# A change to a kernel

A Trainium2 kernel in raw Bass. Each change is traced through the code before it is run; then its result is given, and at the end why.

## The inputs

From the reference program:

~~~python
D_MODEL = 2048
BATCH = 1
SEQ = 256
DEPTH = 1
DEC_BATCH = 8
DEC_SEQ = 4
PAST_LEN = 2048
PAGE_SIZE = 128
SSM_EXPAND = 2
D_INNER = SSM_EXPAND * D_MODEL
HEAD_DIM = 64
SSM_HEADS = D_INNER // HEAD_DIM
N_GROUPS = 8
HEADS_PER_GROUP = SSM_HEADS // N_GROUPS
D_STATE = 128
CONV_WIDTH = 4
CONV_DIM = D_INNER + 2 * N_GROUPS * D_STATE
CHUNK = 128
S5_WIDTH = D_MODEL
S5_GROUP = 16
S5_GROUPS = S5_WIDTH // S5_GROUP
S5_STATE = 64
D_FF = ((8 * D_MODEL // 3 + 255) // 256) * 256
EPS = 1e-6
OFF_XBC = D_INNER
OFF_DT = OFF_XBC + CONV_DIM
OFF_U = OFF_DT + SSM_HEADS
OFF_GA = OFF_U + S5_WIDTH
OFF_GB = OFF_GA + D_MODEL
IN_DIM = OFF_GB + D_MODEL
kernel_name = 'hybrid_ssd_s5_gated_decoder_step'
~~~

The reference program's inputs, by name, type and shape:

~~~text
x_prompt: float32 [1, 256, 2048]
x_sample: float32 [8, 4, 2048]
state_ssm: float32 [1, 8, 64, 64, 128]
state_conv: float32 [1, 8, 3, 6144]
state_s5_re: float32 [1, 8, 128, 64]
state_s5_im: float32 [1, 8, 128, 64]
norm_mix_pre: float32 [1, 2048]
norm_mix_post: float32 [1, 2048]
norm_ffn_pre: float32 [1, 2048]
norm_ffn_post: float32 [1, 2048]
w_in: float32 [1, 2048, 16448]
conv_w: float32 [1, 4, 6144]
conv_b: float32 [1, 6144]
dt_bias: float32 [1, 64]
a_log: float32 [1, 64]
d_ssm: float32 [1, 64]
norm_ssm: float32 [1, 4096]
w_ssm_out: float32 [1, 4096, 2048]
s5_lambda_re: float32 [1, 128, 64]
s5_lambda_im: float32 [1, 128, 64]
s5_log_dt: float32 [1, 128]
s5_b_re: float32 [1, 128, 64, 16]
s5_b_im: float32 [1, 128, 64, 16]
s5_c_re: float32 [1, 128, 16, 64]
s5_c_im: float32 [1, 128, 16, 64]
s5_d: float32 [1, 2048]
w_glu: float32 [1, 2048, 4096]
w_out: float32 [1, 2048, 2048]
w_ffn_up: float32 [1, 2048, 11264]
w_ffn_down: float32 [1, 5632, 2048]
~~~

## The kernel

This version passes the check below. Parts that the changes do not touch are left out, as marked.

~~~python
from contextlib import ExitStack
import numpy as np
import concourse.bass as bass
from concourse import mybir
F32 = mybir.dt.float32
F32R = mybir.dt.float32r
ALU = mybir.AluOpType
ACT = mybir.ActivationFunctionType
ds = bass.ds
P = 128
D_MODEL = 2048
SEQ = 256
DB = 8
DL = 4
T = SEQ + DB * DL
TOK = [(0, 128), (128, 128), (256, 32)]
D_INNER = 2 * D_MODEL
HD = 64
HEADS = D_INNER // HD
NG = 8
HG = HEADS // NG
NS = 128
CW = 4
CONV_DIM = D_INNER + 2 * NG * NS
S5G = 128
S5N = 64
S5C = 16
# ... lines 28 to 30 left out
OFF_B = OFF_XBC + D_INNER
# ... lines 32 to 35 left out
KT = D_MODEL // P
# ... lines 37 to 42 left out
PAIRS = S5G // 2
NK = T // DL
PB = 8
# ... lines 46 to 63 left out
U_ORDER = (0, 4, 1, 5, 2, 6, 3, 7)
# ... lines 65 to 70 left out
SCALE_ORDER = (0, 4, 1, 6, 5, 2, 3, 7)
IN0 = 12
SCAN0 = IN0 + 16
# ... lines 74 to 83 stand in the diff
    return {82: 6, 83: 7}.get(z, z - OUT0 - 15 if OUT0 + 15 <= z < OUT0 + 21 else -1)
SHARED = {
    'states_laid': ('ya_front', 64),
# ... lines 87 to 101 left out
    'mix_landed0': ('h0_landed0', 128), 'mix_landed1': ('h0_landed1', 128), 'mix_landed2': ('h0_landed2', 128),
    'mix_landed3': ('h0_landed3', 128),
    'skip_masked': ('cm_ready', 8), 'skip_added': ('read_copied', 8), 'finals_done': ('off2_ready', 8),
    'm_scaled': ('x_turned', 16), 'x1_scaled': ('xw_ready', 24), 'opening_copied': ('btok_ready', 8),
    'sums_ready': ('x_scales', 6), 'rms_tokens': ('acs_turned', 1), 'rstd_tokens': ('acs_copied', 2),
# ... lines 107 to 114 stand in the diff
         'dt_bias', 'a_log', 'd_ssm', 'norm_ssm', 'w_ssm_out', 's5_lambda',
         's5_b', 's5_c', 's5_d', 's5_skip', 'w_glu', 'w_out',
         'w_ffn_up', 'w_ffn_down']
OUTS = [('y', (P, KT, T)),
        ('ssm_prompt', (NG, NS, HG * HD)),
        ('ssm_sample', (NG, NS, DB, HG * HD)), ('conv_new', (P, NG, 6, 27)), ('s5_new', (P, 2, 9, PAIRS))]
# ... lines 121 to 132 left out
def build(nc, a, o):
    w_in = a['w_in'][0]
    w_ssm_out = a['w_ssm_out'][0]
    w_glu = a['w_glu'][0]
# ... lines 137 to 140 left out
    acs_dram = nc.dram_tensor("acs_scratch", (HEADS, T), F32, kind="Internal").ap()
    eac_dram = nc.dram_tensor("eac_scratch", (HEADS, T - P), F32, kind="Internal").ap()
    mix_dram = nc.dram_tensor("mix_scratch", (P, 3, KT, T), F32, kind="Internal").ap()
    outer_dram = nc.dram_tensor("outer_scratch", (DB * DL, 4, 512 + NS), F32, kind="Internal").ap()
    u_dram = nc.dram_tensor("u_scratch", (D_MODEL, DL * NK), F32, kind="Internal").ap()
    y5_dram = nc.dram_tensor("y5_scratch", (D_MODEL, DL * NK), F32, kind="Internal").ap()
    base = 16512
    top = nc.sbuf_usable_end
    used = {}
    def sb(name, shape, dt, at):
        n = 4
        for s in shape[1:]:
            n *= s
        end = (at + n + 31) // 32 * 32
        assert end <= top, (name, end, top)
        used[name] = (at, end)
        return nc.alloc_sbuf_tensor_at(name, list(shape), dt, offset=at), end
    at = base
    ident, at = sb("ident", [P, P], F32, at)
    ones, at = sb("ones", [P, P], F32, at)
    tri, at = sb("tri", [P, P], F32, at)
    btri, at = sb("btri", [32, 32], F32, at)
    bones, at = sb("bones", [32, 32], F32, at)
    bmask, at = sb("bmask", [32, DB], F32, at)
    hmask, at = sb("hmask", [P, DB], F32, at)
    eps1, at = sb("eps1", [P, 4], F32, at)
    cm, at = sb("cm", [P, DB, 32], F32, at)
    vec, at = sb("vec", [P, 64 + 48 + 192 + 48], F32, at)
    dcol, at = sb("dcol", [P, HEADS // 2], F32, at)
    sx2, at = sb("sx2", [P, 8], F32, at)
    tokv, at = sb("tokv", [P, 13, HEADS], F32, at)
    DT, DTA, ACS, DEC, CDEC = 0, 3, 6, 9, 12
    gtv, at = sb("gtv", [P, 13, HG], F32, at)
    gcv, at = sb("gcv", [P, 5, 6], F32, at)
    gnv, at = sb("gnv", [P, 2, 4], F32, at)
    rstd, at = sb("rstd", [P, T], F32, at)
    sst, at = sb("sst", [P, T], F32, at)
    raw, at = sb("raw", [P, RING, 1024], F32, at)
    ring_raw_at = used["raw"][0]
    w_hi, at = sb("w_hi", [P, RING, 1024], F32R, at)
    w_lo, at = sb("w_lo", [P, RING, 1024], F32R, at)
    h_at = at
    h_hi, at = sb("h_hi", [P, KT, T], F32R, at)
    h_lo, at = sb("h_lo", [P, KT, T], F32R, at)
    free_at = at
    N_PRE, N_POST, N_FPRE, N_FPOST, V_CB, V_CW, V_NS, V_D5 = 0, 16, 32, 48, 64, 112, 304, 336
    ya, at = sb("ya", [P, KT, T], F32, at)
    ya_end = at
    y_hi, at = sb("y_hi", [P, 4, T], F32R, at)
    y_lo, at = sb("y_lo", [P, 4, T], F32R, at)
    craw, at = sb("craw", [P, 2, XR + 1], F32, at)
    cacc, at = sb("cacc", [P, 2, XO], F32, at)
    hist, at = sb("hist", [P, 6, 24], F32, at)
    cnew, at = sb("cnew", [P, 6, 27], F32, at)
    xc, at = sb("xc", [P, 2, 6, T], F32, at)
    zs, at = sb("zs", [P, 2, 4, T], F32, at)
    ssd_at = at
    xdt, at = sb("xdt", [P, 3, 512], F32, at)
    xw, at = sb("xw", [P, 3, 512], F32, at)
    bdec, at = sb("bdec", [P, DB, HEADS], F32, at)
    btok, at = sb("btok", [P, 3, NS], F32, at)
    xwe, at = sb("xwe", [P, 512 + NS], F32R, at)
    bm, at = sb("bm", [P, 2, NS], F32R, at)
    xws, _ = sb("xws", [64, 512], F32R, used["xw"][0] + 2 * 2048)
    bst, _ = sb("bst", [64, NS], F32R, used["btok"][0] + 2 * 4 * NS)
    cbm, at = sb("cbm", [P, T], F32, at)
    abc, at = sb("abc", [P, HG, T], F32, at)
    ee, at = sb("ee", [P, 4, 160], F32, at)
    ht, at = sb("ht", [P, 512], F32, at)
    offe, at = sb("offe", [P, 512], F32, at)
    yb, at = sb("yb", [P, 4, T], F32, at)
    h0, at = sb("h0", [P, DB, 512], F32, at)
    bdx, _ = sb("bdx", [32, DB, HEADS], F32, used["yb"][0])
    cth = craw[:, :, 3:3 + XO]
    th = xdt[:, :, :].rearrange("p c n -> p (c n)")[:, 0:4 * T].rearrange("p (k t) -> p k t", k=4)
    at = ssd_at
    xnat, at = sb("xnat", [P, 3, D_MODEL], F32, at)
    vraw, at = sb("vraw", [P, 4, P], F32, at)
    rowv, at = sb("rowv", [P, 3, HEADS], F32, at)
    dw, at = sb("dw", [P, 7, 3 * HEADS], F32, at)
    sx, at = sb("sx", [P, 4], F32, at)
    dtT, at = sb("dtT", [HEADS, T], F32, at)
    acsT, at = sb("acsT", [HEADS, T], F32, at)
    eacT, at = sb("eacT", [HEADS, T - P], F32, at)
    x_sq, _ = sb("x_sq", [P, D_MODEL], F32, h_at)
    at = used["ya"][0]
    qc, at = sb("qc", [P, 2, PB, 64], F32, at)
    qc2, at = sb("qc2", [P, 2, PB, 64], F32, at)
    so5, at = sb("so5", [P, 2, 2, PB, 72], F32, at)
    pw5, at = sb("pw5", [P, 2, 4, P], F32, at)
    tm5, at = sb("tm5", [P, 2, 512], F32, at)
    en5, at = sb("en5", [P, 9, 2, PAIRS], F32, used["ya"][0] + 28672)
    assert at <= used["xc"][0]
    x_at = used["xc"][0]
    u2, _ = sb("u2", [P, PAIRS, NK], F32, x_at)
# ... lines 236 to 242 stand in the diff
    ct5, at = sb("ct5", [P, 2, PAIRS, S5C], F32, at)
    pq5, at = sb("pq5", [P, 2, DL - 1, PAIRS], F32, at)
    gth, _ = sb("gth", [P, 2, T], F32, used["tm5"][1])
    st5, at = sb("st5", [P, 72, 2, PAIRS], F32, top // 32 * 32 - 72 * 2 * PAIRS * 4)
    assert used["st5"][0] >= used["pq5"][1] and used["pq5"][1] >= used["abc"][0]
    assert used["gth"][1] <= used["en5"][0]
    assert used["st5"][0] + 64 * 2 * PAIRS * 4 >= used["h0"][0]
    pr5, at = sb("pr5", [P, 14, PAIRS], F32, used["craw"][0])
    assert at <= used["hist"][0]
    scr5, _ = sb("scr5", [P, 2, 2 * PAIRS], F32, used["cm"][0])
    rt5, _ = sb("rt5", [P, 2, P], F32, used["cm"][0])
    po5, at = sb("po5", [P, 2, DL, PAIRS], F32, used["tokv"][0])
    a4t, at = sb("a4t", [P, 2, 2, PAIRS], F32, at)
# ... lines 256 to 270 stand in the diff
    gl, at = sb("gl", [P, 2, 2, T], F32, at)
    mg_hi, at = sb("mg_hi", [P, KT, T], F32R, used["v_hi"][0] - 2 * KT * T * 4)
    mg_lo, at = sb("mg_lo", [P, KT, T], F32R, at)
    mW, at = sb("mW", [P, KT, T], F32, used["ya"][0])
    msq, at = sb("msq", [P, 2, T], F32, at)
    fo, at = sb("fo", [P, 4, 3, T], F32, at)
    assert at <= used["mg_hi"][0]
    x1F, _ = sb("x1F", [P, KT, T], F32, used["v_hi"][0])
    f_hi, at = sb("f_hi", [P, FT, T], F32R, free_at)
    f_lo, at = sb("f_lo", [P, FT, T], F32R, at)
    fg, at = sb("fg", [P, 2, 3, T], F32, at)
    fW, at = sb("fW", [P, KT, T], F32, h_at)
    xr, at = sb("xr", [P, KT, T], F32, at)
    assert at <= free_at
    fsq, at = sb("fsq", [P, 2, T], F32, used["tokv"][0])
    assert at <= used["tokv"][1]
    with ExitStack() as ctx:
        acc = [ctx.enter_context(nc.psum_tensor(f"acc{i}", [P, 512], F32)) for i in range(4)]
        side = [ctx.enter_context(nc.psum_tensor(f"side{i}", [P, 512], F32)) for i in range(4)]
        s0, s1, s2, s3 = side
# ... lines 291 to 294 left out
        def sem(name):
            name, _ = SHARED.get(name, (name, 0))
            if name not in sems:
                sems[name] = ctx.enter_context(nc.semaphore(name))
            return sems[name]
# ... lines 300 to 306 left out
        def reach(name, v):
            return sem(name), v + SHARED.get(name, (name, 0))[1]
        def wait(eng, name, v):
            if not isinstance(v, int) or v > 0:
                eng.wait_ge(*reach(name, v))
        def bc(ap, n, axis):
            ap = ap.unsqueeze(axis)
            shape = list(ap.shape)
            shape[axis] = n
            return ap.to_broadcast(shape)
        def front(i):
            return (s2, s3) if i % 2 == 0 else (s0, s1)
        def back(i):
# ... lines 320 to 330 left out
        block = ctx.enter_context(nc.Block())
        @block.sync
        def _(sp):
# ... lines 334 to 336 left out
            def load(c, q, slot, src, n=1024, two=False):
                if not isinstance(c, int) or c >= RING:
                    sp.wait_ge(lo_ready, c - (RING - 1))
                dst = raw[:, slot, 0:n]
                if two:
                    dst = dst.rearrange("p (t s n) -> p t s n", t=n // 256, s=2)
                    halves = [(dst[:, :, k, :], src[:, :, k, :]) for k in range(2)]
                else:
                    dst = dst.rearrange("p (t n) -> p t n", n=src.shape[-1])
# ... lines 346 to 348 left out
            def rows(w, kc):
# ... lines 350 to 356 left out
                sp.wait_ge(sem("conv_rows"), n * 6 + 6)
                sp.dma_start(o['conv_new'][:, n], cnew[:, :, :]).then_inc(sem("conv_stored"), 16)
            def acs_load(n, k):
                v = abc[:, 2 * k:2 * k + 2, :].rearrange("p h t -> p (h t)")
                src = acs_dram.rearrange("(g h) t -> g (h t)", g=NG)[ds(n, 1), 2 * k * T:(2 * k + 2) * T]
                sp.dma_start(v, src.to_broadcast([P, 2 * T])).then_inc(sem("acs_landed"), 16)
            def decay_load(n):
                src = eac_dram.rearrange("(g i h) t -> h g i t", g=NG, h=2)
# ... lines 365 to 442 left out
                sp.wait_ge(sem("heads_ready"), NG)
# ... lines 444 to 467 left out
                    sp.dma_start(dd5[:, :, :], a['s5_skip']).then_inc(sem("skip_landed"), 16)
# ... lines 469 to 480 left out
                    sp.wait_ge(sem("y5_product"), 16)
# ... lines 482 to 515 left out
            def down(k, i):
                r0, n = (i * 4, 4) if i < 8 else (32 + (i - 8) * 3, 3)
                src = w_down[r0 * P:(r0 + n) * P, :].rearrange("(t p) n -> p t n", p=P)[:, :, ds(k * 256, 256)]
# ... lines 519 to 539 left out
        def _(pool):
# ... lines 541 to 586 left out
                pool.wait_ge(sem("xws_ready"), g + 1)
# ... lines 588 to 600 left out
            z = sem("s5_zeros")
# ... lines 602 to 605 left out
            pool.dma_start(bb5[:, 1], a['s5_b'][:, 1]).then_inc(sem("b_landed"), 16)
# ... lines 607 to 609 left out
            pool.dma_start(ct5[:, 0], a['s5_c'][:, 0]).then_inc(sem("c_landed"), 16)
            pool.wait_ge(multiplied, C_TAIL + 2)
            pool.dma_start(ct5[:, 1], a['s5_c'][:, 1]).then_inc(sem("c_landed"), 16)
# ... lines 613 to 615 left out
            def u2_load(q):
# ... lines 617 to 619 left out
                wait(pool, "u2_landed", 128 * q)
                for e in range(2):
                    for j in range(4):
                        src = u_dram.rearrange("(x e c) (j k) -> e j c x k", e=2, c=S5C, j=4)[e, j][:, q * 16:(q + 1) * 16]
                        r = e * 64 + j * 16
                        pool.dma_start(u2[r:r + 16, q * 16:(q + 1) * 16, :], src).then_inc(sem("u2_landed"), 16)
# ... lines 626 to 628 left out
            pool.memset(tt5[:, 1:DL], 0.0).then_inc(z, 1)
            pool.wait_ge(z, 2)
            for k in range(1, DL):
                for e in range(2):
                    r, n = e * 64, 64 - 16 * k
                    pool.dma_start(tt5[r:r + n, k], gs5[r + 16 * k:r + 64]).then_inc(sem("responses_shifted"), 16)
            def y_store(q):
                pool.wait_ge(sem("s5_y_copied"), 4 * q + 4)
                wait(pool, "y5_stored", 128 * q)
# ... lines 638 to 644 stand in the diff
                wait(pool, "yt_landed", 64 * q)
                for h in range(2):
                    for i in range(2):
                        p0 = 4 * (2 * q + i)
                        src = y5_dram.rearrange("(p g x) t -> g p x t", g=2, x=2 * S5C)[h, p0:p0 + 4]
                        pool.dma_start(yt5[:, 4 * q + 2 * h + i, :], src).then_inc(sem("yt_landed"), 16)
# ... lines 651 to 662 left out
        def _(act):
            copy = lambda out, in_, **k: nc.scalar.activation(out, in_, ACT.Copy, **k)
            act.dma_start(vraw[0:16, 2, :], a['norm_mix_pre'][0].rearrange("(i p) -> i p", p=P)).then_inc(sem("pre_landed"), 16)
            def split(c, q, slot, n=1024):
# ... lines 667 to 669 left out
                copy(w_hi[:, slot, 0:n], raw[:, slot, 0:n]).then_inc(hi_ready, 1)
# ... lines 671 to 688 left out
            def conv_in(k, n, c_last, par):
# ... lines 690 to 693 left out
                src = acc_of(par, 8 + k // 2)[k % 2]
# ... lines 695 to 698 left out
                copy(row[:, :, 0:3], hist[:, k, :].rearrange("p (b t) -> p b t", t=3)).then_inc(sem("conv_in_ready"), 1)
                act.wait_ge(sem("conv_in_ready"), n * 6 + (k + 1))
# ... lines 701 to 704 left out
                act.wait_ge(sem("conv_tapped"), n * 18 + 3 * (k + 1))
# ... lines 706 to 731 left out
                        copy(xws[0:32, :], offe[0:32, :]).then_inc(sem("xws_rounded"), 1)
# ... lines 733 to 799 left out
            def u_copy(k, m):
# ... lines 801 to 805 left out
                if m == 1:
                    act.wait_ge(sem("u_ready"), 2 * k + 2)
                    g2, p0 = U_ORDER[k] // 4, U_ORDER[k] % 4 * 8
                    for h in range(2):
                        dst = u_dram.rearrange("(p g x) t -> g p x t", g=2, x=2 * S5C)[g2, p0 + 4 * h:p0 + 4 * h + 4]
# ... lines 811 to 820 left out
            def s5_parameters(t):
# ... lines 822 to 824 left out
                    act.wait_ge(sem("conv_rows"), 6 * NG)
# ... lines 826 to 833 left out
                if t == 35:
                    act.wait_ge(*reach("c_landed", 32))
                    copy(ct5[:, 1], ct5[:, 1], scale=-1.0).then_inc(sem("c_ready"), 1)
# ... lines 837 to 842 left out
            def gate(k):
                wait(act, "gate_stored", 16 * k)
# ... lines 845 to 849 left out
            def p_copy(i, k):
# ... lines 851 to 853 left out
                wait(act, "p_product", i * 2)
                copy(pw5[:, k, :, :], front(i)[k][:, :].rearrange("p (r m) -> p r m", m=P)).then_inc(sem("p_ready"), 1)
            def inputs_copy(i, part):
                act.wait_ge(sem("p_product"), i * 2 + (part + 1))
# ... lines 858 to 861 left out
                block = slice(i * PB, i * PB + PB)
                states = st5[:, 1:64, :, block].rearrange("p k c (r e) -> p e c r k", e=2)
                ends = en5[:, :, :, block].rearrange("p k c (r e) -> p e c r k", e=2)
                for e in range(2):
# ... lines 866 to 883 stand in the diff
                wait(act, "y5_product", i * 2 - 2)
# ... lines 885 to 893 stand in the diff
                    nc.scalar.activation(gsq[:, i % 2, :], yt5[:, i, :], ACT.Square).then_inc(sem("gelu_squared"), 1)
            def gelu_tanh(j):
                for i in (2 * j, 2 * j + 1):
                    act.wait_ge(*reach("gelu_arg", i + 1))
                    nc.scalar.activation(gar[:, i % 2, :], gar[:, i % 2, :], ACT.Tanh, scale=GELU_C * GELU_A).then_inc(sem("gelu_tanh"), 1)
            def v_round(j):
                act.wait_ge(sem("y5_product"), 16)
                act.wait_ge(*reach("s5_scanned", 1))
                for i in (2 * j, 2 * j + 1):
                    act.wait_ge(*reach("gelu_out", i + 1))
                    copy(v_hi[:, i, :], yt5[:, i, :]).then_inc(sem("v_rounded"), 1)
# ... lines 905 to 907 left out
            for z in range(SLOTS):
# ... lines 909 to 928 left out
                        if i == 7:
                            inputs_copy(i, 1)
                if z == OUT0 - 1:
# ... lines 932 to 947 stand in the diff
                    gelu_square(gelu_at(z))
                if v_at(z) >= 0:
                    v_round(v_at(z))
                if z == OUT0 + 15:
                    finals_store()
            gate(15)
            def glu(k, b):
# ... lines 955 to 957 left out
                wait(act, "merged", k - 1)
                nc.scalar.activation(gl[:, b, 0, :], acc[2 * ((129 + b) % 2) + 1][:, 0:T], ACT.Tanh, scale=0.25).then_inc(sem("glu_tanh"), 1)
                act.wait_ge(*reach("glu_summed", k + 1))
                copy(mg_hi[:, ds(k, 1), :].rearrange("p o t -> p (o t)"), gl[:, b, 1, :]).then_inc(sem("glu_rounded"), 1)
# ... lines 962 to 967 left out
            def squared(k, b, c_last, s_sq, s_sum, sq, base_og):
                for m in range(2):
# ... lines 970 to 973 left out
                    wait(act, s_sum, k * 2 + (m - 1))
# ... lines 975 to 982 left out
                copy(rstd[:, :], s0[:, 0:T]).then_inc(sem("rstd_copied"), 1)
# ... lines 984 to 1078 left out
        def _(dve):
# ... lines 1080 to 1113 left out
                dve.wait_ge(sem("conv_in_ready"), n * 6 + (k + 1))
# ... lines 1115 to 1117 left out
                dve.tensor_copy(cnew[:, k, 3:27].rearrange("p (b t) -> p b t", t=3), row[:, :, 4:7]).then_inc(sem("conv_rows"), 1)
# ... lines 1119 to 1121 left out
                        ALU.mult, ALU.add).then_inc(sem("conv_tapped"), 1)
                    dve.wait_ge(sem("conv_tapped"), n * 18 + (3 * k + j))
# ... lines 1124 to 1191 left out
                               ALU.mult).then_inc(sem("xdt_ready"), 1)
                    if t == 2:
                        dve.wait_ge(sem("xdt_ready"), g * 3 + 2)
# ... lines 1195 to 1203 left out
                           ALU.mult).then_inc(sem("xdt_ready"), 1)
                        dve.wait_ge(sem("xdt_ready"), g * 3 + 3)
# ... lines 1206 to 1208 left out
                        dve.wait_ge(sem("xws_rounded"), g + 1)
                        tt(xws[32:64, :], offe[0:32, :], xws[0:32, :].bitcast(F32), ALU.subtract).then_inc(sem("xws_ready"), 1)
# ... lines 1211 to 1221 left out
                        dve.wait_ge(sem("xws_ready"), g + 1)
# ... lines 1223 to 1295 left out
                            dve.tensor_copy(gtv[:, :, :], tokv[:, :, ds(n * HG, HG)]).then_inc(sem("heads_ready"), 1)
                            dve.wait_ge(sem("heads_ready"), n + 1)
# ... lines 1298 to 1383 left out
            def s5_parameters(t):
# ... lines 1385 to 1431 left out
                qr, qi = bc(pr(12), S5C, 2), bc(pr(13), S5C, 2)
# ... lines 1433 to 1453 left out
                return v[:, ds(i, 1), :].rearrange("p o t -> p (o t)")
            for t in range(28):
                outputs_added(t, 7, 1)
# ... lines 1457 to 1466 stand in the diff
                tt(v[1], x1, q1, ALU.mult).then_inc(sem(s + "_products"), 1)
                dve.wait_ge(*reach(s + "_products", i * 4 + (2 * part + 2)))
                dst = bd[:, part, :, :].rearrange("x p (j c) -> x p j c", j=DL)
                if n < DL:
                    dve.tensor_copy(dst[:, :, n, :], src[:, part, block, :])
                tt(dst[:, :, 0:n, :], v[0], v[1], op).then_inc(sem(s + "_matrices"), 1)
                dve.wait_ge(*reach(s + "_matrices", i * 2 + (part + 1)))
            def responses_copy(i):
                dve.wait_ge(*reach("r_product", i + 1))
                wait(dve, "g_product", i)
                dve.tensor_copy(rt5[:, 0, :], front(i)[0][:, 0:P])
# ... lines 1478 to 1484 stand in the diff
                    last = dve.tensor_copy(dst[r], src[r, :, :, e * S5C:(e + 1) * S5C])
                last.then_inc(sem("gs_ready"), 1)
            def q_matrices(i, part):
# ... lines 1488 to 1491 left out
                wait(dve, "r_product", i - 1)
                matrices(i, part, (qc, qc2)[i % 2], bb5, pq5, ALU.subtract, ALU.add, "q", n=DL - 1)
            def o_matrices(i, part):
# ... lines 1495 to 1509 stand in the diff
                dve.wait_ge(sem("scan_stepped"), n)
                tt(scr, bc(col(n), 2, 1), a4t[:, :, :, :], ALU.mult).then_inc(sem("scan_products"), 1)
            def scan_sums(n):
# ... lines 1513 to 1516 left out
            def skip_added():
                dve.wait_ge(*reach("skip_landed", 16))
                dve.wait_ge(sem("gs_ready"), 8)
                tt(gs5[:, :, :], gs5[:, :, :], dd5[:, :, :], ALU.add).then_inc(sem("skip_added"), 1)
# ... lines 1521 to 1529 left out
            def gelu_arg(j):
                for i in (2 * j, 2 * j + 1):
                    dve.wait_ge(*reach("gelu_squared", i + 1))
                    wait(dve, "gelu_out", i - 1)
                    stt(gar[:, i % 2, :], gsq[:, i % 2, :], 1 / GELU_A, yt5[:, i, :], ALU.add, ALU.mult).then_inc(sem("gelu_arg"), 1)
            def gelu_out(j):
                for i in (2 * j, 2 * j + 1):
                    dve.wait_ge(*reach("gelu_tanh", i + 1))
                    stt(yt5[:, i, :], gar[:, i % 2, :], 1.0, yt5[:, i, :], ALU.add, ALU.mult).then_inc(sem("gelu_out"), 1)
            def v_remainder(j):
                for i in (2 * j, 2 * j + 1):
                    dve.wait_ge(*reach("v_rounded", i + 1))
                    tt(v_lo[:, i, :], yt5[:, i, :], v_hi[:, i, :].bitcast(F32), ALU.subtract).then_inc(sem("v_ready"), 1)
            for z in range(SLOTS):
# ... lines 1544 to 1548 left out
                if z == SCAN0:
                    dve.wait_ge(sem("p_copied"), 32)
# ... lines 1551 to 1572 left out
                    q_matrices(i + 1, part)
                if i == 7:
                    o_matrices(0, part)
                if z == SCAN0 + 1:
# ... lines 1577 to 1588 stand in the diff
                    gelu_arg(gelu_at(z))
                if z in (OUT0 + 12, OUT0 + 13):
                    finals(z - OUT0 - 12)
                if z == OUT0 + 13:
# ... lines 1593 to 1595 left out
            def glu(k, b, q):
                for t in range(4):
                    splits(k, C_GLU, t)
                v, skip = gl[:, b % 2, 1, :], mixb[:, b, 0, :]
                dve.wait_ge(*reach(f"mix_landed{b}", 48 + q * 48))
                stt(skip, mixb[:, b, 1, :], 1.0, skip, ALU.add, ALU.mult).then_inc(sem("mix_gated"), 1)
                dve.wait_ge(*reach("mix_gated", k + 1))
                tt(skip, skip, rstd[:, :], ALU.mult).then_inc(sem("mix_normed"), 1)
# ... lines 1604 to 1607 left out
                stt(gb, gb, 1.0, v.rearrange("p (j k) -> p k j", j=DL), ALU.add, ALU.mult).then_inc(sem("glu_gated"), 1)
                dve.wait_ge(*reach("glu_gated", k + 1))
                dve.wait_ge(*reach("mix_normed", k + 1))
                stt(v, mixb[:, b, 2, :], 0.25, skip, ALU.mult, ALU.add).then_inc(sem("glu_summed"), 1)
                dve.wait_ge(*reach("glu_summed", k + 1))
                dve.wait_ge(*reach("glu_rounded", k + 1))
                tt(tile(mg_lo, k), v, tile(mg_hi, k).bitcast(F32), ALU.subtract).then_inc(sem("merged"), 1)
# ... lines 1615 to 1753 left out
            def y_add(i, n):
                dve.wait_ge(sem("y_scaled"), SCALE_ORDER.index(i // 2) + 1)
                v = fW[:, i:i + n, :]
                tt(v, v, xr[:, i:i + n, :], ALU.add).then_inc(sem("y_ready"), 1)
# ... lines 1758 to 1771 left out
        def _(pe):
# ... lines 1773 to 1856 left out
                        pe.wait_ge(sem("conv_in_ready"), g * 6 + (6 + 2 * (l - 9)))
# ... lines 1858 to 1865 left out
            def side_work(t, g, par, ssd, conv, part="both"):
                n = g + 1
                bT, cT = xc[:, par, 0, :], xc[:, par, 1, :]
                if ssd and part != "conv":
# ... lines 1870 to 1887 left out
                        pe.wait_ge(sem("xdt_ready"), g * 3 + 2)
# ... lines 1889 to 1900 left out
                        pe.wait_ge(sem("xdt_ready"), g * 3 + 3)
# ... lines 1902 to 1920 left out
                    if t in H0_PRODUCTS:
# ... lines 1922 to 1929 left out
                        for r in range(4):
                            rows = slice(32 * r, 32 * r + 32)
# ... lines 1932 to 1995 left out
            def responses(i):
                q = (qc, qc2)[i % 2]
                pe.wait_ge(sem("p_ready"), i * 2 + 2)
                for k in range(2):
                    for r in range(4):
                        for g2 in range(2):
                            rows = slice(64 * g2, 64 * g2 + 64)
                            pair = i * PB + 2 * r
# ... lines 2004 to 2007 left out
                last.then_inc(sem("r_product"), 1)
            def responses_turn(i):
                pe.wait_ge(*reach("r_copied", i + 1))
# ... lines 2011 to 2013 left out
            def inputs(i, part):
                if part == 0:
                    pe.wait_ge(*reach("u2_landed", 128 * (i // 2 + 1)))
                    pe.wait_ge(sem("p_ready"), i * 2 + 2)
                    wait(pe, "gs_ready", i)
                    wait(pe, "p_copied", i * 4)
                else:
                    pe.wait_ge(sem("gs_ready"), i + 1)
                for r in range(3) if part == 0 else (3,):
                    for k in range(2):
                        at_ = (2 * (r % 3) + k) * NK
                        for e in range(2):
                            rows = slice(64 * e, 64 * e + 64)
                            bank = back(i)[e] if part == 0 else front(i)[1 - e]
                            for g2 in range(2):
                                cols = slice(64 * g2, 64 * g2 + 64)
# ... lines 2030 to 2063 stand in the diff
                    if z % 2 == 0 and kt == 0:
                        if i > 0:
                            inputs(i - 1, 1)
                        q_turn(i)
                    if z % 2 == 0 and kt == 2:
                        responses(i)
                    if z % 2 == 1 and kt == 1:
                        responses_turn(i)
# ... lines 2072 to 2084 stand in the diff
                between = lambda kt: s5_piece(z, kt)
                if z < 8:
                    if z < 2:
                        pe.wait_ge(sem("u_ready"), 8 + 2 * z)
# ... lines 2089 to 2093 left out
                if z < GATE0:
                    k = 5 + (z - U_LATE) // 4
                    pair = (15 + k) % 2
# ... lines 2097 to 2100 left out
                else:
                    k = (z - GATE0) // 4
                    pair = (113 + k) % 2
# ... lines 2104 to 2108 left out
            def glu(k, b, ready=None):
                if isinstance(k, int) and k < 2:
                    pe.wait_ge(*reach("gate_tanh", 30 + 2 * k))
                wait(pe, "acc_freed", k - 1)
# ... lines 2113 to 2143 left out
            def rstd_spread(n):
# ... lines 2145 to 2147 left out
                last.then_inc(sem("rstd_spread"), 1)
# ... lines 2149 to 2274 left out
def kernel(**inputs):
# ... lines 2276 to 2279 left out
    given = {name: _np.asarray(inputs[name]) for name in NAMES if name in inputs}
    given['state_ssm'] = given['state_ssm'][0].reshape(DB, NG, HG * HD, NS)[list(SAMPLES)].transpose(1, 3, 0, 2)
    rows = given['state_conv'][0].reshape(DB * 3, CONV_DIM)
# ... lines 2283 to 2288 left out
    given['s5_lambda'] = _np.stack([by_pair(raw_['s5_lambda_re']), by_pair(raw_['s5_lambda_im']),
                                    by_pair(_np.repeat(raw_['s5_log_dt'][:, None], S5N, axis=1))], axis=1)
    given['s5_b'] = _np.stack([raw_[f's5_b_{k}'].reshape(2, PAIRS, S5N, S5C).transpose(0, 2, 1, 3).reshape(P, PAIRS, S5C)
                               for k in ('re', 'im')], axis=1)
    given['s5_c'] = _np.stack([raw_[f's5_c_{k}'].reshape(2, PAIRS, S5C, S5N).transpose(0, 3, 1, 2).reshape(P, PAIRS, S5C)
                               for k in ('re', 'im')], axis=1)
# ... lines 2295 to 2308 stand in the diff
        arrays[f"in_{name}_dram"] = x
        a[name] = nc.dram_tensor(f"in_{name}_dram", x.shape, mybir.dt.from_np(x.dtype), kind="ExternalInput").ap()
    for name, shape in OUTS:
# ... lines 2312 to 2315 left out
    rows = out['conv_new'].transpose(3, 1, 2, 0)
    rows = _np.concatenate([rows[:, :, 2:].reshape(27, D_INNER), rows[:, :, 0].reshape(27, NG * NS), rows[:, :, 1].reshape(27, NG * NS)], axis=1)
# ... lines 2318 to 2323 left out
~~~

## The check

Each version is built for the chip and then run in the instruction-level simulator with its race detector on. The run must end, and the outputs must be finite and agree with the reference within bounds. A version can fail by a data race, a semaphore race, a deadlock, NaN or inf, wrong values, a read of memory that it has not written, or a refusal by the build. The simulator fills memory that was never written with NaN and refuses most reads of bytes that still belong to an earlier tile.

## Change 1, to the kernel above

~~~diff
--- before.py
+++ after.py
@@ -74,10 +74,8 @@
 T0 = SCAN0 + 5
 OUT0 = SCAN0 + 31
 FIN0 = OUT0 + 17
-def out_slot(i):
-    return OUT0 + i + i // 2
-def out_block(z):
-    return {out_slot(i): i for i in range(8)}.get(z, -1)
+def out_pair(z):
+    return (z - OUT0 - 1) // 4 if z in (OUT0 + 1, OUT0 + 5, OUT0 + 9, OUT0 + 13) else -1
 def gelu_at(z):
     return {70: 0, 71: 1, 72: 2, 73: 3, 74: 4, 75: 5, 79: 6, 80: 7}.get(z, -1)
 def v_at(z):
@@ -107,8 +105,8 @@
     'x1_squares': ('conv_vectors', 8), 'x1_summed': ('group_vectors', 8),
     'rstd_spread': ('heads_ready', 8 + 16), 'rstd_copied': ('xdt_ready', 24),
     'fw_ready': ('y_rounded', 32), 'opening_blocks': ('cb_masked', 8),
-    'r_product': ('conv_tapped', 144), 'r_copied': ('conv_in_ready', 48), 't_product': ('conv_rows', 48),
-    't_copied': ('heads_ready', 8), 'o_products': ('xws_rounded', 8), 'o_matrices': ('xws_ready', 8),
+    'r_product': ('conv_tapped', 144), 'r_copied': ('conv_in_ready', 48),
+    'o_products': ('xws_rounded', 8), 'o_matrices': ('xws_ready', 8),
 }
 NAMES = ['x_prompt', 'x_sample', 'x_features', 'state_ssm', 'state_conv', 'state_s5',
          'norm_mix_pre', 'norm_mix_post', 'norm_ffn_pre', 'norm_ffn_post', 'w_in', 'conv_w', 'conv_b',
@@ -236,7 +234,7 @@
     bbt, _ = sb("bbt", [P, 3, PAIRS, S5C], F32, x_at)
     uo, _ = sb("uo", [P, 2, T], F32, used["u2"][1] - 2 * T * 4)
     assert used["uo"][0] >= used["zs"][0] and used["uo"][1] <= used["zs"][0] + 4 * T * 4
-    tt5, at = sb("tt5", [P, DL, PAIRS, S5C], F32, used["u2"][1])
+    tt5, at = sb("tt5", [P, DL, S5C, PAIRS], F32, used["u2"][1])
     gs5 = tt5[:, 0]
     bb5, _ = sb("bb5", [P, 2, PAIRS, S5C], F32, used["xdt"][0])
     assert used["bb5"][0] >= used["tt5"][0] + 4 * PAIRS * S5C and used["bb5"][1] <= used["xws"][0]
@@ -256,15 +254,17 @@
     assert at <= used["tokv"][1]
     lam, at = sb("lam", [P, 3, PAIRS], F32, used["po5"][1] + 2 * PAIRS * 4)
     assert at <= used["tokv"][1]
-    dd5, _ = sb("dd5", [P, PAIRS, S5C], F32, used["bb5"][0])
-    tbd, _ = sb("tbd", [P, 2, PB, 64], F32, used["pw5"][0])
+    dd5, _ = sb("dd5", [P, S5C, PAIRS], F32, used["bb5"][0])
+    qc3, _ = sb("qc3", [P, 2, PB, 64], F32, used["pw5"][0])
+    assert used["qc3"][1] <= used["pw5"][1]
     fin5, at = sb("fin5", [P, 2, 9, PAIRS], F32, used["ct5"][0])
     tmf, at = sb("tmf", [P, 9, PAIRS], F32, at)
     assert at <= used["ct5"][1]
     yt5, _ = sb("yt5", [P, KT, T], F32, used["u2"][0])
-    gsq, at = sb("gsq", [P, 2, T], F32, used["tt5"][0])
-    gar, at = sb("gar", [P, 2, T], F32, at)
-    assert at <= used["tt5"][1]
+    gsq, at = sb("gsq", [P, 2, T], F32, used["qc3"][0])
+    assert at <= used["qc3"][1]
+    gar, at = sb("gar", [P, 2, T], F32, used["tm5"][0])
+    assert at <= used["tm5"][1]
     v_hi, at = sb("v_hi", [P, KT, T], F32R, used["st5"][0])
     v_lo, at = sb("v_lo", [P, KT, T], F32R, at)
     mixb, at = sb("mixb", [P, 4, 3, T], F32, used["ya"][0])
@@ -638,7 +638,7 @@
                 for e in range(2):
                     for j in range(4):
                         dst = y5_dram.rearrange("(x e c) (j k) -> e j c x k", e=2, c=S5C, j=4)[e, j][:, q * 16:(q + 1) * 16]
-                        r = e * 64 + j * 16
+                        r = e * 64 + (DL - 1 - j) * 16
                         pool.dma_start(dst, u2[r:r + 16, q * 16:(q + 1) * 16, :]).then_inc(sem("y5_stored"), 16)
             def y_load(q):
                 pool.wait_ge(sem("y5_stored"), 128 * (q + 1))
@@ -866,18 +866,12 @@
                     src = (back(i)[e] if part == 0 else front(i)[1 - e])[:, 0:2 * n * NK].rearrange("p (r c k) -> p c r k", c=2, k=NK)
                     copy(states[:, e, :, r0:r0 + n, :], src[:, :, :, 0:63])
                     copy(ends[:, e, :, r0:r0 + n, :], src[:, :, :, 63:72]).then_inc(sem("p_copied"), 1)
-            def t_block(i):
-                if i == 0:
-                    act.wait_ge(sem("responses_shifted"), 96)
-                    act.wait_ge(sem("p_product"), 16)
-                wait(act, "t_product", i * 2 - 2)
-                for j in range(DL):
-                    last = copy(tbd[:, i % 2, :, 16 * j:16 * j + 16], tt5[:, DL - 1 - j, i * PB:i * PB + PB, :])
-                last.then_inc(sem("tbd_ready"), 1)
-            def t_copy(i, h):
-                act.wait_ge(*reach("t_product", i * 2 + (h + 1)))
-                p0 = i * PB + 4 * h
-                copy(u2[:, p0:p0 + 4, :], ((s0, s1), (s2, s3))[i % 2][h][:, 0:4 * NK].rearrange("p (g k) -> p g k", k=NK)).then_inc(sem("t_copied"), 1)
+            def y_copy(i):
+                for g2 in range(2):
+                    act.wait_ge(sem("y5_product"), i * 2 + (g2 + 1))
+                    bank = ((s0, s1), (s2, s3))[i % 2][g2]
+                    v = u2[:, i * PB:i * PB + PB, :].rearrange("p (r g) k -> p g r k", g=2)[:, g2]
+                    copy(v, bank[:, 0:4 * NK].rearrange("p (g k) -> p g k", k=NK)).then_inc(sem("s5_y_copied"), 1)
             def states_lay(i, k0=0):
                 if i == 0:
                     act.wait_ge(sem("scan_stepped"), 63)
@@ -885,9 +879,12 @@
                 copy(so5[:, i % 2, :, :, k0:NK],
                      st5[:, k0:NK, :, i * PB:i * PB + PB].rearrange("p k c g -> p c g k")).then_inc(sem("states_laid"), 1)
             def states_lay_first():
+                act.wait_ge(sem("s5_zeros"), 1)
                 act.wait_ge(sem("scan_stepped"), 55)
                 copy(so5[:, 0, :, :, 0:56], st5[:, 0:56, :, 0:PB].rearrange("p k c g -> p c g k")).then_inc(sem("first_laid"), 1)
             def gelu_square(j):
+                if j == 0:
+                    act.wait_ge(sem("y5_product"), 12)
                 for i in (2 * j, 2 * j + 1):
                     act.wait_ge(sem("yt_landed"), 64 * (i // 4 + 1))
                     wait(act, "gelu_arg", i - 1)
@@ -932,16 +929,16 @@
                     states_lay_first()
                 if z == OUT0:
                     states_lay(0, 56)
-                if 0 <= out_block(z) < 7:
-                    states_lay(out_block(z) + 1)
+                    states_lay(1)
+                if out_pair(z - 1) >= 0:
+                    for i in (0, 1):
+                        y_copy(2 * out_pair(z - 1) + i)
+                if 0 <= out_pair(z - 1) < 3:
+                    states_lay(2 * out_pair(z - 1) + 2)
+                if 0 <= out_pair(z - 2) < 3:
+                    states_lay(2 * out_pair(z - 2) + 3)
                 if z > GATE0 and z % 4 == 0:
                     gate((z - GATE0) // 4 - 1)
-                if T0 <= z < T0 + 24:
-                    if (z - T0) % 3 == 1:
-                        t_block((z - T0) // 3)
-                    if (z - T0) % 6 == 5:
-                        for h in range(4):
-                            t_copy((z - T0) // 3 - 1 + h // 2, h % 2)
                 if gelu_at(z - 1) >= 0:
                     gelu_tanh(gelu_at(z - 1))
                 if gelu_at(z) >= 0:
@@ -1457,10 +1454,10 @@
                 split_at(7, t)
                 side_work(t, 7, 1, True, False)
                 s5_parameters(t)
-            def matrices(i, part, bd, src, pows, re_sub, im_rev, s, n=DL):
+            def matrices(i, part, bd, src, pows, re_sub, im_rev, s, n=DL, back=1):
                 block = slice(i * PB, i * PB + PB)
                 xr, xi = [bc(src[:, k, block, :], n, 2) for k in range(2)]
-                qr, qi = [bc(pows[:, k, 0:n, block].rearrange("x j p -> x p j"), S5C, 3) for k in range(2)]
+                qr, qi = [bc(pows[:, k, 0:n, block][:, ::back].rearrange("x j p -> x p j"), S5C, 3) for k in range(2)]
                 v = [tm5[:, k, 0:PB * n * S5C].rearrange("x (p j c) -> x p j c", p=PB, j=n) for k in range(2)]
                 x0, q0, x1, q1, op = ((xr, qr, xi, qi, re_sub), (xi, qr, xr, qi, im_rev))[part]
                 tt(v[0], x0, q0, ALU.mult).then_inc(sem(s + "_products"), 1)
@@ -1478,7 +1475,7 @@
                 dve.tensor_copy(rt5[:, 1, :], front(i)[1][:, 0:P]).then_inc(sem("r_copied"), 1)
             def gs_copy(i):
                 dve.wait_ge(sem("g_product"), i + 1)
-                dst = gs5[:, i * PB:i * PB + PB, :].rearrange("p (r g) c -> p g r c", g=2)
+                dst = gs5[:, :, i * PB:i * PB + PB].rearrange("p c (r g) -> p g r c", g=2)
                 src = front(i)[0][:, 2 * P:4 * P].rearrange("p (g r x) -> p g r x", g=2, r=4)
                 for e in range(2):
                     r = slice(64 * e, 64 * e + 64)
@@ -1495,15 +1492,10 @@
                 if i < 2:
                     dve.wait_ge(*reach("r_product", 7 + i))
                     dve.wait_ge(sem("c_ready"), 1)
-                wait(dve, "y5_product", i * 2 - 2)
-                matrices(i, part, (qc, qc2)[i % 2], ct5, po5, ALU.add, ALU.subtract, "o")
-            def y_add(i):
-                dve.wait_ge(*reach("t_copied", i * 2 + 2))
-                for g2 in range(2):
-                    dve.wait_ge(sem("y5_product"), i * 2 + (g2 + 1))
-                    bank = ((s0, s1), (s2, s3))[i % 2][g2]
-                    v = u2[:, i * PB:i * PB + PB, :].rearrange("p (r g) k -> p g r k", g=2)[:, g2]
-                    tt(v, v, bank[:, 0:4 * NK].rearrange("p (g k) -> p g k", k=NK), ALU.add).then_inc(sem("s5_y_copied"), 1)
+                if i == 2:
+                    dve.wait_ge(sem("p_product"), 16)
+                wait(dve, "y5_product", i * 2 - 4)
+                matrices(i, part, (qc, qc2, qc3)[i % 3], ct5, po5, ALU.add, ALU.subtract, "o", back=-1)
             col = lambda n: st5[:, n, :, :]
             scr = scr5[:, :, :].rearrange("p k (c g) -> p k c g", c=2)
             def scan_products(n):
@@ -1577,12 +1569,14 @@
                     skip_added()
                 if z in (T0 + 6, T0 + 12):
                     o_matrices(1, (z - T0 - 6) // 6)
-                if out_block(z - 1) >= 0:
-                    i = out_block(z - 1)
-                    y_add(i)
-                    if i + 2 < 8:
-                        o_matrices(i + 2, 0)
-                        o_matrices(i + 2, 1)
+                if z in (T0 + 15, T0 + 18):
+                    o_matrices(2, (z - T0 - 15) // 3)
+                if out_pair(z - 1) >= 0 and 2 * out_pair(z - 1) + 3 < 8:
+                    for part in range(2):
+                        o_matrices(2 * out_pair(z - 1) + 3, part)
+                for part in range(2):
+                    if out_pair(z - 2 - part) >= 0 and 2 * out_pair(z - 2 - part) + 4 < 8:
+                        o_matrices(2 * out_pair(z - 2 - part) + 4, part)
                 if gelu_at(z - 1) >= 0:
                     gelu_out(gelu_at(z - 1))
                 if gelu_at(z) >= 0:
@@ -2030,34 +2024,37 @@
                                 last = mm(bank[cols, at_:at_ + NK], pw5[rows, k, r, cols], u2[rows, i * PB + 2 * r + g2, :], **one)
                 last.then_inc(sem("p_product"), 1)
             def t_products(i):
-                if i == 0:
-                    pe.wait_ge(sem("p_copied"), 32)
-                pe.wait_ge(sem("tbd_ready"), i + 1)
-                wait(pe, "t_copied", i * 2 - 2)
-                for h in range(2):
-                    for p in range(4 * h, 4 * h + 4):
-                        for e in range(2):
-                            rows = slice(64 * e, 64 * e + 64)
-                            last = mm(((s0, s1), (s2, s3))[i % 2][h][rows, (p % 4) * NK:(p % 4 + 1) * NK], tbd[rows, i % 2, p, :], u2[rows, i * PB + p, :], **one)
-                    last.then_inc(sem("t_product"), 1)
-            def s5_out(i):
-                q, banks = (qc, qc2)[i % 2], ((s0, s1), (s2, s3))[i % 2]
-                if i == 0:
-                    pe.wait_ge(*reach("t_copied", 16))
-                if i == 0:
-                    pe.wait_ge(*reach("first_laid", 1))
-                pe.wait_ge(*reach("states_laid", i + 1))
-                pe.wait_ge(*reach("o_matrices", i * 2 + 2))
-                wait(pe, "s5_y_copied", i * 2 - 2)
+                banks = ((s0, s1), (s2, s3))[i % 2]
+                for r in range(4):
+                    for e in range(2):
+                        for g2 in range(2):
+                            rows, half = slice(64 * e, 64 * e + 64), 64 * (e ^ g2)
+                            pair = i * PB + 2 * r + g2
+                            mm(banks[g2][half:half + 64, r * NK:(r + 1) * NK], tt5[rows, :, :, pair].rearrange("p k c -> p (k c)"), u2[rows, pair, :],
+                               start=r == 0, stop=False)
+            def state_products(i):
+                q, banks = (qc, qc2, qc3)[i % 3], ((s0, s1), (s2, s3))[i % 2]
                 for r in range(4):
                     for k in range(2):
                         for e in range(2):
                             for g2 in range(2):
-                                rows = slice(64 * g2, 64 * g2 + 64)
-                                last = mm(banks[g2][64 * e:64 * e + 64, r * NK:(r + 1) * NK], q[rows, k, 2 * r + e, :],
-                                          so5[rows, i % 2, k, 2 * r + e, :], start=k == 0, stop=k == 1)
+                                rows, half = slice(64 * g2, 64 * g2 + 64), 64 * (e ^ g2)
+                                last = mm(banks[g2][half:half + 64, r * NK:(r + 1) * NK], q[rows, k, 2 * r + e, :],
+                                          so5[rows, i % 2, k, 2 * r + e, :], start=False, stop=k == 1)
                                 if r == 3 and k == 1 and e == 1:
                                     last.then_inc(sem("y5_product"), 1)
+            def s5_out(j):
+                if j == 0:
+                    pe.wait_ge(sem("p_copied"), 32)
+                    pe.wait_ge(sem("responses_shifted"), 96)
+                    pe.wait_ge(*reach("first_laid", 1))
+                pe.wait_ge(*reach("states_laid", 2 * j + 2))
+                pe.wait_ge(*reach("o_matrices", 4 * j + 4))
+                wait(pe, "s5_y_copied", 4 * j)
+                t_products(2 * j)
+                t_products(2 * j + 1)
+                state_products(2 * j)
+                state_products(2 * j + 1)
             def s5_piece(z, kt):
                 if IN0 <= z < SCAN0:
                     i = (z - IN0) // 2
@@ -2072,13 +2069,8 @@
                         inputs(i, 0)
                     if z == SCAN0 - 1 and kt == 3:
                         inputs(7, 1)
-                if T0 <= z < T0 + 24:
-                    i = (z - T0) // 3
-                    if (z - T0) % 6 == 5 and kt == 0:
-                        t_products(i - 1)
-                        t_products(i)
-                if out_block(z) >= 0 and kt == 2:
-                    s5_out(out_block(z))
+                if out_pair(z) >= 0 and kt == 2:
+                    s5_out(out_pair(z))
             pe.wait_ge(sem("y_split"), 32)
             for z in range(SLOTS):
                 c, kc = C_TAIL + z, z % 4
@@ -2295,14 +2287,16 @@
     given['state_s5'] = _np.stack([raw_[f'state_s5_{k}'].reshape(DB, 2, PAIRS, S5N).transpose(1, 3, 0, 2).reshape(P, DB, PAIRS)
                                    for k in ('re', 'im')], axis=2)
     skip = raw_['s5_d'].reshape(2, PAIRS // 2, 2, S5C)
-    given['s5_skip'] = _np.zeros((P, PAIRS, S5C), _np.float32)
+    given['s5_skip'] = _np.zeros((P, S5C, PAIRS), _np.float32)
     for e in range(2):
         for c in range(S5C):
-            given['s5_skip'][64 * e + 48 + c, :, c] = skip[:, :, e, c].T.reshape(PAIRS)
+            given['s5_skip'][64 * e + 48 + c, c, :] = skip[:, :, e, c].T.reshape(PAIRS)
     x = _np.concatenate([_np.asarray(inputs['x_prompt'])[0], _np.asarray(inputs['x_sample']).reshape(DB * DL, D_MODEL)])
     given['x_features'] = x.reshape(T, KT, P).transpose(2, 1, 0)
     quarters = [2 * (i // 4) + i % 2 + 8 * (i % 4 // 2) for i in range(KT)]
-    given['w_glu'] = given['w_glu'].reshape(1, KT, P, 2 * D_MODEL)[:, quarters].reshape(1, D_MODEL, 2 * D_MODEL)
+    by_tile = given['w_glu'].reshape(1, KT, 4, 2, S5C, 2 * D_MODEL)[:, quarters]
+    by_tile = _np.stack([by_tile[:, i, :, ::-1] if i % 4 // 2 else by_tile[:, i] for i in range(KT)], axis=1)
+    given['w_glu'] = by_tile.reshape(1, D_MODEL, 2 * D_MODEL)
     arrays, a, o = {}, {}, {}
     for name in NAMES:
         x = _np.ascontiguousarray(given[name])
~~~

### Trace

1. Hunks in order.
- `out_slot`/`out_block` become `out_pair`, at slots OUT0+1, +5, +9, +13.
- SHARED loses `t_product` (conv_rows, 48) and `t_copied` (heads_ready, 8).
- `tt5`, `gs5`, `dd5` go channel-major; `tbd` goes; `qc3` lies over `pw5`, `gsq` over `qc3`, `gar` over `tm5`.
- `y_store` reverses j.
- ACT: `t_block` and `t_copy` go; `y_copy` arrives; `states_lay` is rescheduled; two waits are added.
- DVE: `matrices` gets `back`; `gs_copy` is re-laid; `y_add` goes; `o_matrices` uses three buffers.
- PE: `t_products` and `state_products` accumulate in s0..s3; `s5_out` works on pairs.
- Host: `s5_skip` and `w_glu` are re-laid.

2. Slots. IN0=12, SCAN0=28, T0=33, OUT0=59. `out_pair` gives 0,1,2,3 at z=60,64,68,72. `(z-OUT0-1)//4` at 72 is 3. Good.

3. Does the layout of `tt5` read correctly? Shape [P,4,16,64]: k steps 1024 and c steps 64, so `"p k c -> p (k c)"` is one step of 64 with count 64. Both K=64 rows and 64 output partitions start at 0 or 64. `gs_copy` writes `p g r c` from an equally shaped source. The shift DMAs move whole `gs5` rows, and `dd5` has the same shape as `gs5`. This closes.

4. Are the PSUM groups sound? `t_products(i)` starts at r=0: (e,g2)=(0,0) bank0 half 0; (0,1) bank1 half 64; (1,0) bank0 half 64; (1,1) bank1 half 0. Each bank-and-half gets exactly one start. The Trainium skill's PSUM page says this clears the whole bank on the quadrants written, and later writes without it overwrite where the bit is clear. So r=1..3 overwrite their columns, then `state_products` with `start=False` adds k=0 and k=1. Columns reach 4*72=288 floats, within 512. Neighbouring matmuls from different row tiles go to different banks or halves. Sound.

5. Do values line up? The old column block j held shift DL-1-j; now block k holds shift k, so output time is DL-1-k. `y_store` reads `(DL - 1 - j) * 16`, and `back=-1` reverses the o powers the same way. The half is e^g2 in both product functions, so odd pairs have halves swapped in `y5_dram`. Tile i with `i % 4 // 2` equal to 1 is h=1, the odd pairs; its 128 rows are (4 p, 2 e, 16 c), and `[:, i, :, ::-1]` flips e. The GLU contraction is consistent.

6. Is `qc3` free? It is 4096 bytes and so is `pw5`. Its first write, i=2 at z=48, follows `p_product` 16. For i=3, `y5_product` ≥ 2 frees `qc`; for i=5, ≥ 6 frees `qc3` used by block 2. `gsq` first waits `y5_product` 12, past block 5, the last user of `qc3`. `gar` over `tm5`: DVE's last `o_matrices` (7) is at z=69, and the wait inside `matrices` after each part covers its products before `gelu_arg` at 70. Closed.

7. Does the output ladder run? Before pair 0: `o_matrices` 0, 1 give 4; `states_lay(0,56)` and `states_lay(1)` at z=59 give 2. Pair 1 (z=64) needs 8 and 4: i=2 by z=51, i=3 at z=61; lays 2 and 3 at z=61 and 62. Pair 3 needs 16 and 8: i=6 at z=66 and 67, i=7 at z=69; lays 6 and 7 at z=69 and 70. PE also waits `s5_y_copied` 4j, made by `y_copy` of the previous pair; four increments per pair, 16 in all, match the pool's 4q+4. No cycle.

8. `y_copy` overwrites `u2` in place. Its wait, `y5_product` ≥ 2i+g2+1, comes from matmuls issued after all of the pair's `t_products`; the tensor engine page says matmuls complete in program order. Reads are finished.

9. What did the removed blocks contribute to shared counters? `reach` returns `v + SHARED.get(name, (name, 0))[1]`, and `sem` maps the name to the shared semaphore. The removed `t_copy` did `.then_inc(sem("t_copied"), 1)` for 8 blocks times 2 halves, 16 increments on `heads_ready`, from 8 up to 24. The untouched entry reads `'rstd_spread': ('heads_ready', 8 + 16)`. Its base of 24 is the 8 group increments (`sp.wait_ge(sem("heads_ready"), NG)`) plus those 16.

10. Does anything replace the 16? `y_copy` increments `s5_y_copied`, waited on without offset by the pool through `sem(...)` at 4q+4, so it is not stacked on `heads_ready`. `y5_product`, `states_laid` and `o_matrices` keep their own bases and counts. No printed added line increments `heads_ready`. After the S5 phase it stands at 8, not 24.

11. The consumer: `rstd_spread(n)` on PE ends `last.then_inc(sem("rstd_spread"), 1)`, giving 9. A later step is ACT's `copy(rstd[:, :], s0[:, 0:T]).then_inc(sem("rstd_copied"), 1)`. The wait line itself is left out. By `reach`, the first one asks for 24+1=25. One increment per call for the few norms cannot supply the 16 missing ones. ACT would stay there, `rstd_copied` would not come, and everything behind the norm would stop. An unoffset wait would have been met already by the group increments, contrary to the table's purpose.

12. `t_product` on `conv_rows` at 48: removing its 16 matters only for names stacked at 64, and the SHARED lines 87 to 101 are left out. The printed waits on `conv_rows`, such as `6 * NG`, are at or below 48.

13. Weighing: the new products, layouts and reuses close. The stale base of `rstd_spread` does not; it would stop ACT at a norm copy on every schedule, before any output comparison. The one doubt is the unprinted wait. The forecast is a hang.

Verdict before the run: it deadlocks (chance of passing: 6 in 100).

### Result

The version failed with a data race.

~~~text
PsumBankConflict: PSUM bank conflict (core 0): PE WRITE(side1) and the earlier PE WRITE(side1) both use PSUM bank 5, partitions 64-95, and nothing orders them: the earlier instruction is PE instruction #8295 and engine PE is only synchronized with PE instructions through #8239. PSUM collision: two Tensor Engine matmuls from different row tiles (stationary operands at SBUF partitions 0 and 64, tiling mode 64x64) write the same PSUM bank quadrant (partitions 64-127 and 64-127) without ordering. The PE array runs different row tiles of one tiling mode concurrently; on trn2 this is NRT error 1004 (PSUM_COLLISION) at 4 or more fp32 columns per matmul and silently wrong sums at 1-2 columns.
Prior Instruction I-19926 :  PE Matmult out=[dt.float32@side1_set+32984:[[512, 64], [1, 72]]] in=[dt.float32@u2_112_set+504:[[4608, 64], [1, 72]], dt.float32@tt5_115_set+7:[[4096, 64], [64, 64]]] start_tensor_calc=False stop_tensor_calc=False tile_size=(64, 64) tile_position=(0, 64) 
Current Instruction I-19946 :  PE Matmult out=[dt.float32@side1_set+32768:[[512, 64], [1, 72]]] in=[dt.float32@so5_108_set+147456:[[2304, 64], [1, 72]], dt.float32@qc_106_set+65536:[[1024, 64], [1, 64]]] start_tensor_calc=False stop_tensor_calc=False tile_size=(64, 64) tile_position=(64, 64) 
~~~

## Trying a fix

The message names two PE writes to side1, partitions 64-95. I-19926 (`tt5` pair 7, rows at 0) is `t_products(0)` at r=3, e=0, g2=1; I-19946 (`so5`, rows at 64) is `state_products(0)` at r=k=e=0, g2=1. The former takes its rows from e, the latter from g2, yet both write half e^g2. Hence bank 1 half 64, and likewise half 0 of bank 1 and half 64 of bank 0, change row tile. Change 1's direct call of `state_products` after `t_products` has no wait between. A counted completion before `state_products` covers both blocks. Steps 9 to 11 also hold by the printed table: `heads_ready` lost 16 increments below `rstd_spread`, as `conv_rows` did. Counting each row tile's last writes supplies both sixteens, leaving the stacked bases unchanged.

~~~diff
--- before.py
+++ after.py
@@ -107,4 +107,5 @@
     'fw_ready': ('y_rounded', 32), 'opening_blocks': ('cb_masked', 8),
     'r_product': ('conv_tapped', 144), 'r_copied': ('conv_in_ready', 48),
+    't_product': ('conv_rows', 48), 't_high': ('heads_ready', 8),
     'o_products': ('xws_rounded', 8), 'o_matrices': ('xws_ready', 8),
 }
@@ -2031,6 +2032,8 @@
                             rows, half = slice(64 * e, 64 * e + 64), 64 * (e ^ g2)
                             pair = i * PB + 2 * r + g2
-                            mm(banks[g2][half:half + 64, r * NK:(r + 1) * NK], tt5[rows, :, :, pair].rearrange("p k c -> p (k c)"), u2[rows, pair, :],
-                               start=r == 0, stop=False)
+                            last = mm(banks[g2][half:half + 64, r * NK:(r + 1) * NK], tt5[rows, :, :, pair].rearrange("p k c -> p (k c)"), u2[rows, pair, :],
+                                      start=r == 0, stop=False)
+                            if r == 3:
+                                last.then_inc(sem(("t_product", "t_high")[e]), 1)
             def state_products(i):
                 q, banks = (qc, qc2, qc3)[i % 3], ((s0, s1), (s2, s3))[i % 2]
@@ -2054,4 +2057,6 @@
                 t_products(2 * j)
                 t_products(2 * j + 1)
+                pe.wait_ge(*reach("t_product", 4 * j + 4))
+                pe.wait_ge(*reach("t_high", 4 * j + 4))
                 state_products(2 * j)
                 state_products(2 * j + 1)
~~~

Each block gives two increments per row tile, so a pair gives four on each name and the waits at 4j+4 put every `tt5` product before the pair's state products. Across pairs `s5_y_copied` already orders the banks. Sixteen increments return `conv_rows` to 64 and `heads_ready` to 24, below `rstd_spread`. Remaining risks are the left-out SHARED entries, the unfinished accumulation groups and values not yet compared; passing is likelier than not. Chance of passing: 72 in 100.

The patched version stopped with an error in the simulator.

~~~text
RuntimeError: I-19955: start=False matmul into side0 outside an open accumulation group in that PSUM bank (none started, already stopped, or the data belongs to another group): missing start=True?
~~~

### A second try, on top of the first

The first fault no longer shows: the run passes the side1 writes and reaches a second fault that the race hid. Counting from I-19946, the old second state product, the old first is I-19945. If the two added waits take two numbers, the first is now I-19947, and I-19955 is the ninth: r=1, k=0, e=0, g2=0, writing half 0 of side0. `start=r == 0` in `t_products` opens one group per bank and half, with four r column blocks. But `stop=k == 1` in `state_products`, also from change 1, closes it at r=0, so r=1 with `start=False` finds it closed. The same happens in every half of all four banks. A repair is to close each group once, at its last write, r=3 and k=1; a new start in `state_products` would discard the `tt5` products.

~~~diff
--- before.py
+++ after.py
@@ -2044,5 +2044,5 @@
                                 rows, half = slice(64 * g2, 64 * g2 + 64), 64 * (e ^ g2)
                                 last = mm(banks[g2][half:half + 64, r * NK:(r + 1) * NK], q[rows, k, 2 * r + e, :],
-                                          so5[rows, i % 2, k, 2 * r + e, :], start=False, stop=k == 1)
+                                          so5[rows, i % 2, k, 2 * r + e, :], start=False, stop=r == 3 and k == 1)
                                 if r == 3 and k == 1 and e == 1:
                                     last.then_inc(sem("y5_product"), 1)
~~~

Each bank and half now has one start, at r=0 of `t_products`, and one stop, at r=3, k=1 of `state_products`. At r=0 the k=1 stop of half 0 did not make the half 64 write of side0 fail, so halves appear to be tracked apart. `y_copy` reads only after `y5_product`, counted on the bank's closing write. Values and the restored counts are still untested, and left-out SHARED entries remain a risk; passing is likelier. Chance of passing: 77 in 100.

The patched version passed the check.

The run confirms both patches together; the patched version was not run on a chip. The waits cure the collision, giving up the overlap of `state_products(2 * j)` with `t_products(2 * j + 1)`. As matmuls complete in order, the `t_high` wait alone would do. The first try's "likewise half 0 of bank 1" is false: both functions use rows at 64 there. The `rstd_spread` wait is left out, so the printed table bears out the counts of steps 9 and 10 but not, as the first try has it, the hang of step 11; no run tested the restored counts alone.

## Why change 1 failed

By the Trainium skill's PSUM page, different row tiles of one tiling mode may not write one bank × quadrant together: a chip gives error 1004 from 4 columns up, and these write 72. Previously `pe.wait_ge(*reach("t_copied", 16))` separated the phases. The simulator also refused the `start=False` write of r=1 after the `stop` of r=0 in the same half of side0; the old `start=k == 0, stop=k == 1` reopened the group for each r. By that page `last_mm` does nothing on hardware, so this harms no chip, and the second patch only quiets the check; the waits of the first remove the fault that a chip meets only if the two writes overlap in time.

The trace in hindsight. Step 4 went wrong: "Neighbouring matmuls from different row tiles go to different banks or halves. Sound." It checked start flags and adjacent matmuls, and did not compare the row tiles that the two functions use for the same bank-half: `rows` is `64 * e` in one and `64 * g2` in the other. In-order completion, used in step 8 for the reads of `u2`, does not exclude overlap of the writes. Step 4 also left out the `stop` flags, so it missed that `stop=k == 1` closes at r=0 a group that r=1 to 3 still need.

Steps 9 and 10 counted correctly: 16 increments vanish while `rstd_spread` keeps base 24. The patched version puts 16 back on `heads_ready` through `t_high`. The hang of step 11 was not reached in any run, and its wait line is left out. Step 13's "The new products, layouts and reuses close" repeats the error of step 4 and is false. It ranked the hang first, although the pair work begins at slot 60 and the norm comes after the S5 slots, so the bank clash is met earlier.

To carry over. When tiled matmuls of one tiling mode write the same PSUM bank, in one accumulation or not, compare for each bank and quadrant the row tile of every writer, and look for a completion wait or an explicit drain wherever the row tile changes. For the simulator, check also that each accumulation group is stopped only at its last write.
